# A change to a kernel

A Trainium2 kernel in raw Bass. Each change is traced through the code before it is run; then its result is given, and at the end why.

## The inputs

From the reference program:

~~~python
D_MODEL = 1024
BATCH = 1
SEQ = 256
DEPTH = 2
HEAD_DIM = 64
ROPE_THETA = 500000.0
ROT_DIM = HEAD_DIM // 4
GRID_W = 64
EPS = 1e-6
NEG_INF = -1e30
QBLK = 128
A_HEADS = 3 * D_MODEL // (4 * HEAD_DIM)
A_WIDTH = A_HEADS * HEAD_DIM
A_PATTERNS = ((128, 1), (512, 4), (2048, 16))
B_GROUP_DIM = 64
B_GROUPS = D_MODEL // (4 * B_GROUP_DIM)
B_WIDTH = B_GROUPS * B_GROUP_DIM
B_CHUNK = 128
EVEN_IN = 3 * A_WIDTH + 2 * B_WIDTH
C_HEADS = D_MODEL // (2 * HEAD_DIM)
C_Q_RANK = D_MODEL // 4
C_KV_RANK = D_MODEL // 8
C_NOPE = HEAD_DIM
C_ROPE = HEAD_DIM // 2
C_V = HEAD_DIM
D_HEADS = D_MODEL // (2 * HEAD_DIM)
D_KV_HEADS = 2
D_GROUP = D_HEADS // D_KV_HEADS
D_THETA = 10000.0
ODD_IN = C_Q_RANK + C_KV_RANK + C_ROPE + (D_HEADS + 2 * D_KV_HEADS) * HEAD_DIM
N_EXPERTS = 16
EC_FACTOR = 2
EXPERT_FF = 512
N_Q_HEADS = 8
N_KV_HEADS = 2
GROUP = N_Q_HEADS // N_KV_HEADS
WINDOW = 128
ATTN_BLOCK = WINDOW
Q_WIDTH = N_Q_HEADS * HEAD_DIM
KV_WIDTH = N_KV_HEADS * HEAD_DIM
def setup_inputs(seed=0):
    out = dict(first_inputs(seed))
    for name, value in second_inputs(seed + 1).items():
        if name != "x":
            out[name + "_2"] = value
    return out
def setup_inputs(seed=0):
    import zlib
    import numpy as np
    out = dict(_drawn_inputs(seed))
    spreads = {}
    factors = {'even_gmlp_norm': 2.966,
     'even_b_spatial': 2.881,
     'odd_cq_norm': 8.0,
     'odd_ckv_norm': 8.0,
     'odd_dq_norm': 8.0,
     'odd_dk_norm': 8.0,
     'norm_ffn1_2': 4.677,
     'norm_mix_2': 3.495,
     'norm_ffn2_2': 5.541,
     'attn_sinks_2': 18.126,
     'conv_ln_g_2': 22.343,
     'conv_ln_b_2': 23.126,
     'gate_a_b_2': 51.319,
     'gate_x_b_2': 33.801,
     'norm_final_2': 22.141,
     'conv_b_b_2': 8.0,
     'lru_conv_b_2': 4.944,
     'rel_bias_2': 3.226}
    for name, (base, spread) in spreads.items():
        noise = np.random.default_rng([zlib.crc32(name.encode()), seed]).standard_normal(out[name].shape)
        drawn = base * np.exp(spread * noise) if base else spread * noise
        out[name] = jnp.asarray(drawn.astype(out[name].dtype))
    for name, factor in factors.items():
        out[name] = (out[name] * factor).astype(out[name].dtype)
    return out
~~~

## The kernel

This version passes the check below. Parts that the changes do not touch are left out, as marked.

~~~python
from contextlib import ExitStack
import concourse.bass as bass
import numpy as np
from concourse import mybir
F32 = mybir.dt.float32
F32R = mybir.dt.float32r
ACT = mybir.ActivationFunctionType
ALU = mybir.AluOpType
AX = mybir.AxisListType
P = 128
T = 256
NT = T // P
D = 1024
KD = D // P
SLOT = 4096
RING = 6
EPS, LN_EPS = 1e-6, 1e-5
OFF = -1e30
E, CAP = 16, 32
GRP = P // CAP
FF = 2816
FT = FF // P
UNITS = 3 * FT
UNIT = SLOT // 4
SPLIT = 4
HD = 64
A_HEADS, C_HEADS, G_HEADS, S_HEADS = 12, 8, 8, 8
# ... lines 28 to 34 left out
START, N_SLOTS = {}, 0
# ... lines 36 to 44 left out
    at, out = 0, {}
# ... lines 46 to 51 left out
SPAN = 512
def build(nc, stream, ahead, params, consts, buckets, final_rows, x_in, out):
    ctx = ExitStack()
    with ctx:
        def sb(name, shape, dt=F32):
            return ctx.enter_context(nc.sbuf_tensor(name, shape, dt))
        def sem(name):
            return ctx.enter_context(nc.semaphore(name))
# ... lines 60 to 62 left out
        xn = sb("xn", [P, NT, D])
# ... lines 64 to 71 left out
        stat = sb("stat", [P, 256])
        ones = sb("ones", [E, T])
        bank = [ctx.enter_context(nc.psum_tensor(f"bank{i}", [P, 512], F32)) for i in range(8)]
        spread = nc.dram_tensor("spread", [8, SPAN], F32)
# ... lines 76 to 81 left out
        W = work
# ... lines 83 to 94 left out
        act_hi, act_lo = part("act_hi", work_base, 3072, [2, T]), part("act_lo", work_base, 3584, [2, T])
        unit_hi, unit_lo = part("unit_hi", work_base, 5632, [SPLIT, UNIT]), part("unit_lo", work_base, 9728, [SPLIT, UNIT])
        few_hi, few_lo = part("few_hi", cat_base, 0, [2, UNIT]), part("few_lo", work_base, 12312, [2, UNIT])
# ... lines 98 to 102 left out
        x_loaded = sem("x_loaded")
        slot_in = [sem(f"slot_in{i}") for i in range(RING)]
# ... lines 105 to 111 stand in the diff
        xn_done = [sem("xn0_done"), sem("xn1_done")]
        turned = sem("turned")
        turn_out = [sem("turn_out_act"), sem("turn_out_dve")]
        turn_src = sem("turn_src")
        proj_done = [sem("proj0_done"), sem("proj1_done")]
        proj_free = [sem("proj0_free"), sem("proj1_free")]
# ... lines 118 to 143 left out
        scattered = sem("scattered")
        scatter_added = sem("scatter_added")
# ... lines 146 to 149 left out
        unit_used = sem("unit_used")
# ... lines 151 to 174 left out
        final_in = sem("final_in")
# ... lines 176 to 188 left out
        def step(eng, ins):
            ins.then_inc(dve_step, 1)
            dve_steps[0] += 1
            eng.wait_ge(dve_step, dve_steps[0])
# ... lines 193 to 279 left out
        pcur = region(12288, (T,))
        ybuf = region(12544, (D,))
# ... lines 282 to 293 left out
        TURNS, TURN_AT = [], {}
        for name, groups in (("n0", norm_groups(0)), ("a", A_GROUPS), ("cat_a", gated_group()), ("n1", norm_groups(1)),
                             ("n2", norm_groups(2)), ("c1", C1_GROUPS), ("c2", C2_GROUPS), ("c3", C3_GROUPS),
                             ("n3", norm_groups(3)), ("n4", norm_groups(4)), ("n5", norm_groups(5)),
                             ("s1", S1_GROUPS), ("cat_s", cat_groups(2)), ("n6", norm_groups(6)),
                             ("n7", norm_groups(7)), ("n8", norm_groups(8)), ("n9", norm_groups(9))):
            TURN_AT[name] = (len(TURNS), len(TURNS) + len(groups))
            TURNS += groups
        SPLIT_TURNS = ("n0", "cat_a", "n2", "n4", "cat_s", "n6", "n7", "n9")
        TURN_DONE, totals = [], {}
        for name, (first, end) in TURN_AT.items():
# ... lines 305 to 308 left out
        def turn_pe(pe, name, lo=0, hi=None):
            first, end = TURN_AT[name]
            for g in range(first + lo, end if hi is None else first + hi):
                if g >= 4:
                    pe.wait_ge(*TURN_DONE[g - 4])
                for src, at, rows, cols in TURNS[g][0]:
                    out = bank[g % 4][0:rows, at:at + cols]
                    if name == "s1" and g == end - 1:
                        last = nc.tensor.matmul(out, src, flip, start=True, stop=True)
                    else:
                        last = nc.tensor.transpose(out, src, ident)
                last.then_inc(turned, 1)
        def turn_evac(eng, which, name):
            for g in range(*TURN_AT[name]):
# ... lines 323 to 325 left out
                for dst, (rows, at, n), gain in TURNS[g][1]:
                    src = bank[g % 4][0:rows, at:at + n]
# ... lines 328 to 335 left out
        def split_evac(eng, which, name, j):
# ... lines 337 to 341 left out
            low = cat_lo if name.startswith("cat") else norm_lo
            for kk in range(2):
                k = 2 * j + kk
                src, high = bank[g % 4][:, kk * T:(kk + 1) * T], hT_hi[:, k, :]
# ... lines 346 to 354 left out
        def turns_out(eng, name):
            first, end = TURN_AT[name]
# ... lines 357 to 362 left out
        def down_unit(f):
            return min(3 * f + 4, UNITS - 1)
        PASS = 8
        PASS_UNITS = 3 * PASS
        STAGE_UNITS = {"a_in": 24, "a_out": 8, "c_in": 12, "c_out": 8, "ffn0": UNITS, "s_out": 8, "ffn1": UNITS,
                       "ffn2": UNITS, "r_out": 8, "ffn3": UNITS}
        def slot_end(name, u):
# ... lines 370 to 375 stand in the diff
            LOW_BASE[name] = sum(low_count(i, STAGE_UNITS[i] - 1) for i in LOW_BASE)
        def raw_unit(name, u):
            return slot(START[name] + u // 4)[:, (u % 4) * UNIT:(u % 4 + 1) * UNIT]
# ... lines 379 to 392 stand in the diff
            n = START[name] + u // 4
            v.wait_ge(hi_done, UNIT_BASE[name] + u + 1 + PASS_UNITS * it)
            low = nc.vector.tensor_tensor(low_buf(name, u), raw_unit(name, u), high_buf(name, u).bitcast(F32),
                                          ALU.subtract)
            low.then_inc(slot_used[n % RING] if slot_end(name, u) else lo_done, 1)
        def high_ready(pe, name, u, it=0):
            pe.wait_ge(hi_done, UNIT_BASE[name] + u + 1 + PASS_UNITS * it)
        def low_ready(pe, name, u, it=0):
# ... lines 401 to 405 left out
        PROJ, PROJ_AT = [], {}
        SPLIT_PROJ = {"a_in": "n0", "a_out": "cat_a", "c_in": "n2", "c_out": "cat_c", "s_out": "cat_s", "r_out": None}
        TURNED_FROM = {"cat_a": 3, "cat_c": 4, "cat_s": 2}
        def left_ready(pe, name, j):
# ... lines 410 to 414 left out
            else:
                pe.wait_ge(*TURN_DONE[TURN_AT[turns][0] + j - TURNED_FROM.get(turns, 0)])
        def plain(n, width, last=True):
# ... lines 418 to 422 left out
        def stage(name, items):
# ... lines 424 to 439 left out
        def split_stage(m):
            for name in SPLIT_PROJ:
                first, end = PROJ_AT[name]
# ... lines 443 to 448 left out
        def freed(m, t):
            return sum(1 for i in range(m + 1) if i not in UNCOUNTED and not (i in LAST_ADDS and (t == 1 or split_stage(i)[0] in TAILS)))
# ... lines 451 to 464 left out
        def split_proj_pe(pe, name, after=None):
            first, end = PROJ_AT[name]
            left_lo = norm_lo if name in ("a_in", "c_in") else cat_lo
            for m in range(first, end):
# ... lines 469 to 492 left out
                for j in range(4):
# ... lines 494 to 511 left out
                    mm.then_inc(unit_used, 1)
                    if after is not None:
                        after(m - first, j)
        def split_proj(eng, which, name, dst=None, midway=None, after=None, among=None, evac=None):
# ... lines 516 to 537 left out
        def proj_out(eng, m, t):
            if split_stage(m):
                name, c = split_stage(m)
                eng.wait_ge(unit_used, UNIT_BASE[name] + 4 * c + 4)
# ... lines 542 to 546 left out
        def proj_copy_one(eng, m, t, dst, scalar=None):
            proj_out(eng, m, t)
            src = proj_bank(m, t)[:, 0:PROJ[m][4]]
            if len(dst.shape) == 3:
                src = src.rearrange("p (h c) -> p h c", h=dst.shape[1])
            if t == 0 or scalar:
                nc.scalar.activation(dst, src, ACT.Copy).then_inc(proj_free[t], 1)
            else:
                nc.vector.tensor_copy(dst, src).then_inc(proj_free[t], 1)
        def proj_copy(eng, name, t, dst):
            first, end = PROJ_AT[name]
            for m in range(first, end):
                proj_copy_one(eng, m, t, dst(m - first))
        def projected(eng, name):
            m = PROJ_AT[name][1] - 1
            eng.wait_ge(proj_free[0], freed(m, 0))
            eng.wait_ge(proj_free[1], freed(m, 1))
        def residual_add(v, name):
            first, end = PROJ_AT[name]
            for m in range(first, end):
# ... lines 567 to 636 stand in the diff
        HEADS = {
            "a": [(qkA[h // 2][half_rows(h), :], qkA[6 + h // 2][half_rows(h), :],
# ... lines 639 to 652 left out
        def pair_stat(g, what):
            at = 20 * (g % 3) + 4 * ("top", "sums", "sink", "sink_exp", "rsum").index(what)
# ... lines 655 to 675 left out
        def weigh_pe(pe, name, i):
            g, heads = PAIR_AT[name] + i, HEADS[name][2 * i:2 * i + 2]
            ge(pe, cat_low, g - 1)
            for s in range(NT):
                for hh in range(2):
                    if s == 0:
                        pe.wait_ge(probsT_done, 2 * g + hh + 1)
                    at = hh * NT * T + s * T
                    mm = nc.tensor.matmul(bank[2 + g % 2][64 * hh:64 * hh + 64, 0:T], heads[hh][2](s),
                                          PROBS_T[name][:, g % 2, at:at + T], start=(s == 0), stop=(s == NT - 1),
                                          skip_group_check=True)
# ... lines 687 to 799 left out
        def rope(v, items, half, signal=None, at=TMP, scratch=W):
# ... lines 801 to 843 left out
                nc.vector.tensor_tensor(gate_v, gate_v, pc("gmlp").unsqueeze(1).to_broadcast([P, NT, 256]),
                                        ALU.mult).then_inc(gating_in, 1)
# ... lines 846 to 908 left out
        C_IN = PROJ_AT["c_in"][0]
# ... lines 910 to 1052 left out
        def moe_pe(pe, l, n0):
# ... lines 1054 to 1079 left out
            def group(g, first):
                seen = 4 * l + g
                later = 0 if first else 32 * (g - 1)
                for e in range(GRP):
# ... lines 1084 to 1096 left out
                    for half, n in enumerate((na, nb)):
                        w = weights(half, n).rearrange("p (k m c) -> p k m c", k=4, m=2)
                        for kk in range(4):
                            for j in range(4):
                                mm = nc.tensor.matmul(bank[4 + e % 2][32 * j:32 * j + 32, 0:256],
# ... lines 1102 to 1104 left out
                                                      skip_group_check=True)
# ... lines 1106 to 1109 left out
                    pe.wait_ge(expert_act, 4 * seen + e + 1)
                    nc.tensor.transpose(bank[6][:, 0:P], act_e[:, e % 2, :], ident).then_inc(expert_turned, 1)
                    pe.wait_ge(expert_actT, 4 * seen + e + 1)
                    w = weights(2, nd).rearrange("p (j c) -> p j c", j=4)
                    if e >= 1:
                        pe.wait_ge(y_out[0], 4 * seen + e)
                        pe.wait_ge(y_out[1], 4 * seen + e)
                    for j in range(4):
                        for i in range(4):
                            mm = nc.tensor.matmul(bank[7][32 * i:32 * i + 32, 0:256],
                                                  actT_e[:, e % 2, j * CAP:(j + 1) * CAP],
                                                  w[:, j, i * 256:(i + 1) * 256], start=(j == 0), stop=(j == 3),
                                                  skip_group_check=True)
# ... lines 1123 to 1127 left out
                if first:
                    pe.wait_ge(route_act, a + 2)
# ... lines 1130 to 1140 stand in the diff
                pe.wait_ge(scatter_added, 4 * l + g)
                gather_pe(pe, lambda t: pick_g[:, t, :])
                pe.wait_ge(hcur_out[0], 4 * l + 1 + g)
                pe.wait_ge(hcur_out[1], 4 * l + 1 + g)
                group(g, False)
        def hcur_act(act, l, q, g=0):
            act.wait_ge(gathered, 8 * l + 1 + 2 * g)
            for k in range(4):
                last = nc.scalar.activation(hcur[:, k, :], bank[0][:, k * P:(k + 1) * P], ACT.Copy,
                                            scale=gains[:, q, k:k + 1])
            last.then_inc(hcur_out[0], 1)
        def moe_act(act, l, n0):
# ... lines 1153 to 1160 left out
            def others():
                act.wait_ge(route_pe, s + 4)
                nc.scalar.activation(pcur, bank[0][:, 0:T], ACT.Copy)
                nc.scalar.activation(putT[:, 1, :], bank[0][:, T:2 * T], ACT.Copy).then_inc(route_act, 1)
            def group(g, first):
                seen = 4 * l + g
                for e in range(GRP):
                    nd = moe_slots(n0, e, first)[2]
                    act.wait_ge(expert_gu, 4 * seen + e + 1)
                    nc.scalar.activation(silu_e[:, e % 2, :], bank[4 + e % 2][:, 0:P], ACT.Silu).then_inc(expert_silu, 1)
                    if e == 0:
                        act.wait_ge(scattered, seen + 1)
                    if first and e == 2:
                        act.wait_ge(ahead_used, AHEAD * (l + 1))
                    else:
                        act.wait_ge(slot_used[nd % RING], nd // RING + 1 + (0 if first else 2 * (g - 1)))
                    for i in range(2):
                        last = nc.scalar.activation(ybuf[32 * e:32 * e + 32, i * 256:(i + 1) * 256],
                                                    bank[7][32 * i:32 * i + 32, 0:256], ACT.Copy)
                    last.then_inc(y_out[0], 1)
                    if first and e == 1:
                        others()
                    if first and e == 2 and l == 1:
                        act.dma_start(W[:, 0:D], bass.AP(tensor=final_rows.tensor, offset=0, ap=[[0, P], [1, D]]))\
                           .then_inc(final_in, 16)
# ... lines 1186 to 1189 left out
        def hcur_dve(v, l, q, g=0):
            v.wait_ge(gathered, 8 * l + 2 + 2 * g)
            for k in range(4, KD):
                last = nc.vector.tensor_scalar(hcur[:, k, :], bank[1][:, (k - 4) * P:(k - 3) * P], gains[:, q, k:k + 1],
                                               None, ALU.mult)
            last.then_inc(hcur_out[1], 1)
        def moe_dve(v, l, n0):
# ... lines 1197 to 1207 left out
            src, dst = scan_a, scan_b
            for _ in range(CAP // 8):
                step(v, nc.vector.max(top8, src))
                step(v, nc.vector.match_replace(dst, top8, src, -1.0))
                src, dst = dst, src
# ... lines 1213 to 1215 left out
            nc.vector.tensor_scalar(placed, placed, -1.0, None, ALU.add).then_inc(route_dve, 1)
# ... lines 1217 to 1225 left out
            for t in range(NT):
                last = nc.vector.tensor_tensor(pickg[:, t, :].rearrange("p (e c) -> p e c", e=E),
                                               pick[:, t, :].rearrange("p (e c) -> p e c", e=E),
                                               aff[:, t, :].unsqueeze(2).to_broadcast([P, E, CAP]), ALU.mult)
            last.then_inc(route_dve, 1)
            def others():
# ... lines 1232 to 1238 stand in the diff
                    v.wait_ge(expert_silu, 4 * seen + e + 1)
                    nc.vector.tensor_tensor(act_e[:, e % 2, :], silu_e[:, e % 2, :], bank[4 + e % 2][:, P:2 * P],
                                            ALU.mult).then_inc(expert_act, 1)
                    v.wait_ge(expert_turned, 4 * seen + e + 1)
                    nc.vector.tensor_copy(actT_e[:, e % 2, :], bank[6][:, 0:P]).then_inc(expert_actT, 1)
                    if e == 0:
                        v.wait_ge(scattered, seen + 1)
                    if first and e == 2:
                        v.wait_ge(ahead_used, AHEAD * (l + 1))
                    else:
                        v.wait_ge(slot_used[nd % RING], nd // RING + 1 + (0 if first else 2 * (g - 1)))
                    for i in range(2, 4):
                        last = nc.vector.tensor_copy(ybuf[32 * e:32 * e + 32, i * 256:(i + 1) * 256],
                                                     bank[7][32 * i:32 * i + 32, 0:256])
# ... lines 1253 to 1268 stand in the diff
            with pool.Fori(1, E // GRP) as g:
                pool.wait_ge(scattered, 4 * l + g + 1)
# ... lines 1271 to 1284 stand in the diff
                        pe.wait_ge(*TURN_DONE[turns + k // 2])
                    nc.tensor.matmul(out, high[:, k, :], hT_hi[:, k, :], start=(k == 0), stop=False)
                    nc.tensor.matmul(out, high[:, k, :], norm_lo[:, k, :], start=False, stop=False)
                low_ready(pe, name, u, it)
                for k in range(KD):
                    mm = nc.tensor.matmul(out, low[:, k, :], hT_hi[:, k, :], start=False, stop=(k == KD - 1))
                mm.then_inc(unit_used, 1)
            def gate_up(f, it=0):
                if f >= 4:
                    pe.wait_ge(ffn_act, base + f - 3 + PASS * it)
                hidden(f, gate_unit(f), 0, it)
# ... lines 1296 to 1326 stand in the diff
            gate_up(1)
            down(0)
            with pe.Fori(0, 2) as it:
# ... lines 1330 to 1336 left out
        def ffn_act_engine(act, i):
            base, name = FT * i, f"ffn{i}"
            def tile(f, it=0):
# ... lines 1340 to 1343 left out
                act.wait_ge(unit_used, UNIT_BASE[name] + up_unit(f) + 1 + PASS_UNITS * it)
# ... lines 1345 to 1356 left out
        def ffn_dve(v, i):
            base, name = FT * i, f"ffn{i}"
            def tile(f, it=0):
# ... lines 1360 to 1364 left out
                if f >= 2:
                    v.wait_ge(unit_used, UNIT_BASE[name] + down_unit(f - 2) + 1 + PASS_UNITS * it)
                up = bank[4 + f % 4][:, T:2 * T]
                nc.vector.tensor_tensor(act_f[:, f % 2, :], silu_f[:, f % 2, :], up, ALU.mult).then_inc(ffn_product, 1)
                nc.vector.tensor_tensor(act_hi[:, f % 2, :], silu_f[:, f % 2, :], up, ALU.mult).then_inc(ffn_product, 1)
# ... lines 1370 to 1376 left out
            with v.Fori(0, 2) as it:
                for f in range(2, 2 + PASS):
# ... lines 1379 to 1393 stand in the diff
        def tap_parts(c, j):
            return glu[:, c, j:j + T], conv_s[c], convw[:, c, j:j + 1]
        def s_mix_pe(pe):
            n0 = START["s_in"]
            places = [(n0, 0, P), (n0, 2 * P, 3 * P), (n0 + 1, 0, P), (n0 + 1, 2 * P, 3 * P)]
# ... lines 1399 to 1439 left out
        def s_mix_act(act):
            n0 = START["s_in"]
# ... lines 1442 to 1462 left out
            nc.scalar.activation(vS[:, :, :].rearrange("p a b -> p (a b)"), bank[7][:, 0:T], ACT.Copy).then_inc(v_out, 1)
            turn_evac(act, 0, "s1")
            attend_act(act, "s")
            def conv_silu():
# ... lines 1467 to 1474 left out
                for j in (2, 3):
                    act.wait_ge(silu_done, j - 1)
                    nc.scalar.activation(hT_hi[:, 2 * j:2 * j + 2, :], silu_s[:, 2 * j - 4:2 * j - 2, :],
                                         ACT.Copy).then_inc(turn_hi, 1)
            split_proj(act, 0, "s_out", midway=conv_silu)
        def s_mix_dve(v):
            v.wait_ge(x_ready, 4)
# ... lines 1482 to 1501 left out
            nc.vector.scalar_tensor_tensor(spread_sb, bank[0][0:8, :], HD ** 0.5, off_mask, ALU.mult,
                                           ALU.add).then_inc(spread_ready, 1)
# ... lines 1504 to 1516 left out
            taps(112, 114)
            turn_evac(v, 1, "s1")
# ... lines 1519 to 1524 stand in the diff
            for t in range(NT):
                last = nc.vector.bn_stats(stat[:, 136 + 6 * t:142 + 6 * t], conv_bank[t][:, :])
            step(v, last)
            for t in range(NT):
                last = nc.vector.bn_aggr(stat[:, 148 + 2 * t:150 + 2 * t], stat[:, 136 + 6 * t:142 + 6 * t])
            step(v, last)
            nc.vector.tensor_scalar(stat[:, 80:84], stat[:, 148:152], LN_EPS, None, ALU.add).then_inc(power_in, 1)
            v.wait_ge(power_out, POWERS["ln"] + 1)
# ... lines 1533 to 1544 left out
        def r_mix_pe(pe):
            n0 = START["r_in"]
# ... lines 1547 to 1621 left out
        def r_mix_dve(v):
# ... lines 1623 to 1644 left out
            for g in range(4):
# ... lines 1646 to 1652 left out
                for i in range(2 * LW):
                    j, k = i // 2, 2 * g + i % 2
                    src = pad_r[:, k, j:j + T]
# ... lines 1656 to 1672 left out
            nc.vector.scalar_tensor_tensor(tnh, spare, 1.0, tnh, ALU.add, ALU.mult).then_inc(rec_dve, 1)
# ... lines 1674 to 1691 left out
            split_low(v, "r_out", 1)
# ... lines 1693 to 1695 left out
            output_low(2)
# ... lines 1697 to 1702 stand in the diff
        def _(sp):
# ... lines 1704 to 1726 left out
            def load_ahead(l):
                sp.wait_ge(x_ready, l + 1)
# ... lines 1729 to 1732 left out
            marks = [START["moe0"] + RING, START["moe1"] + RING]
            refills(RING, marks[0])
            load_ahead(0)
# ... lines 1736 to 1742 stand in the diff
        @block.scalar
        def _(act):
            def norm(p, q):
                norm_act(act, p, f"n{q}")
                if f"n{q}" not in SPLIT_TURNS:
                    turn_evac(act, 0, f"n{q}")
# ... lines 1749 to 1751 left out
            norm(1, 1)
            moe_act(act, 0, START["moe0"])
            norm(2, 2)
# ... lines 1755 to 1762 stand in the diff
            act.dma_start(off_mask, buckets[32:40, :]).then_inc(bucket_in, 16)
            norm(6, 5)
            s_mix_act(act)
            norm(7, 6)
            ffn_act_engine(act, 1)
            norm(8, 7)
            ffn_act_engine(act, 2)
            norm(9, 8)
            r_mix_act(act)
            r_gates_act(act)
            act.wait_ge(*X_SOURCE[10])
            act.dma_start(W[:, 0:D], bass.AP(tensor=final_rows.tensor, offset=D, ap=[[0, P], [1, D]]))\
               .then_inc(final_in, 16)
            norm(10, 9)
            ffn_act_engine(act, 3)
            norm_act(act, 11)
        @block.vector
        def _(v):
            nc.vector.memset(ones[:, :], 1.0).then_inc(scattered, 1)
            norm_dve(v, 0, 0)
            v.wait_ge(const_in, 32)
            a_mix_dve(v)
            norm_dve(v, 1, 1)
            moe_dve(v, 0, START["moe0"])
            norm_dve(v, 2, 2)
# ... lines 1788 to 1795 stand in the diff
            norm_dve(v, 7, 6)
            ffn_dve(v, 1)
            norm_dve(v, 8, 7)
            ffn_dve(v, 2)
            norm_dve(v, 9, 8)
# ... lines 1801 to 1817 stand in the diff
            norm_pe(pe, 0)
            a_mix_pe(pe)
            norm_pe(pe, 1)
            moe_pe(pe, 0, START["moe0"])
# ... lines 1822 to 1837 left out
def rope_table(pos, width, theta):
    half = width // 2
# ... lines 1840 to 1843 left out
def constant_columns():
# ... lines 1845 to 1851 left out
    count = sum(((gap % d == 0) & (np.abs(gap) // d <= w // (2 * d))).astype(np.int64)
# ... lines 1853 to 1897 left out
        w, at = s[n].reshape(P, KD, 512), 0
# ... lines 1899 to 1967 left out
~~~

## The check

Each version is built for the chip and then run in the instruction-level simulator with its race detector on. The run must end, and the outputs must be finite and agree with the reference within bounds. A version can fail by a data race, a semaphore race, a deadlock, NaN or inf, wrong values, a read of memory that it has not written, or a refusal by the build. The simulator fills memory that was never written with NaN and refuses most reads of bytes that still belong to an earlier tile.

## Change 1, to the kernel above

~~~diff
--- before.py
+++ after.py
@@ -105,7 +105,10 @@
         slot_used = [sem(f"slot_used{i}") for i in range(RING)]
         x_ready = sem("x_ready")
         x_half = sem("x_half")
+        x_part = sem("x_part")
         tail_done = sem("tail_done")
+        scatter_part = sem("scatter_part")
+        z_done = sem("z_done")
         sq_done = sem("sq_done")
         power_in = sem("power_in")
         power_out = sem("power_out")
@@ -370,6 +373,7 @@
             return u % 4 == 3 or u == STAGE_UNITS[name] - 1
         def low_count(name, u):
             return sum(1 for i in range(u + 1) if not slot_end(name, i))
+        FOLLOWS_UNITS = ("ffn1", "ffn2", "ffn3")
         UNIT_BASE, LOW_BASE = {}, {}
         for name in STAGE_UNITS:
             UNIT_BASE[name] = sum(STAGE_UNITS[i] for i in UNIT_BASE)
@@ -379,14 +383,14 @@
         def depth(name):
             return 2 if name == "r_out" else SPLIT
         def high_buf(name, u):
-            return (few_hi if name == "r_out" else unit_hi)[:, u % depth(name), :]
+            return few_hi[:, u % 2, :] if name == "r_out" else unit_hi[:, (UNIT_BASE[name] + u) % SPLIT, :]
         def low_buf(name, u):
-            return (few_lo if name == "r_out" else unit_lo)[:, u % depth(name), :]
+            return few_lo[:, u % 2, :] if name == "r_out" else unit_lo[:, (UNIT_BASE[name] + u) % SPLIT, :]
         def split_high(act, name, u, it=0):
             n = START[name] + u // 4
             if u % 4 == 0:
                 act.wait_ge(slot_in[n % RING], 16 * (n // RING + 1) + 16 * it)
-            if u >= depth(name):
+            if u >= depth(name) or name in FOLLOWS_UNITS:
                 act.wait_ge(unit_used, UNIT_BASE[name] + u - depth(name) + 1 + PASS_UNITS * it)
             nc.scalar.activation(high_buf(name, u), raw_unit(name, u), ACT.Copy).then_inc(hi_done, 1)
         def split_low(v, name, u, it=0):
@@ -567,70 +571,157 @@
                 for t in range(NT):
                     early = m == end - 1 and t == 0 and name in TAILS
                     if early:
-                        v.wait_ge(tail_done, TAILS.index(name) + 1)
+                        v.wait_ge(tail_done, TAIL_AT[name])
                     else:
                         proj_out(v, m, t)
                     xs = x[:, t, (m - first) * 512:(m - first + 1) * 512]
                     add = nc.vector.tensor_tensor(xs, proj_bank(m, t)[:, :], xs, ALU.add)
                     if early:
-                        add.then_inc(x_half, 1)
+                        add.then_inc(x_part, 1)
                     else:
                         add.then_inc(x_ready if m == end - 1 and t == 1 else proj_free[t], 1)
         X_SOURCE = [(x_loaded, 16), (x_ready, 1), (scatter_added, 4), (x_ready, 2), (scatter_added, 8), (x_ready, 3),
                     (x_ready, 4), (x_ready, 5), (x_ready, 6), (x_ready, 7), (x_ready, 8), (x_ready, 9)]
         TAILS = ["a_out", "c_out", "ffn0", "s_out", "ffn1", "ffn2", "ffn3"]
-        X_HALF = {1: 1, 3: 2, 6: 3, 7: 4, 8: 5, 9: 6, 11: 7}
+        PARTS, TAIL_AT, count, tails = {}, {}, 0, 0
+        for p, name in ((1, "a_out"), (2, "moe0"), (3, "c_out"), (4, "moe1"), (6, "ffn0"), (7, "s_out"), (8, "ffn1"),
+                        (9, "ffn2"), (10, "r_out"), (11, "ffn3")):
+            if name.endswith("_out"):
+                first, end = PROJ_AT[name]
+                PARTS[p] = [(proj_free[0], freed(first, 0)), (proj_free[1], freed(first, 1))]
+                if name in TAILS:
+                    count, tails = count + 1, tails + 1
+                    PARTS[p].append((x_part, count))
+                    TAIL_AT[name] = tails
+                else:
+                    PARTS[p].append((proj_free[0], freed(end - 1, 0)))
+            else:
+                count += 12 if name.startswith("moe") else 3
+                PARTS[p] = [(x_part, count - 2), (x_part, count - 1), (x_part, count)]
+                if name.startswith("ffn"):
+                    TAIL_AT[name] = tails + 1
+                    tails += 3
+        PARTS[0] = [X_SOURCE[0]] * 3
         POWERS = {name: i for i, name in enumerate(
-            ["n0", "gmlp", "n1", "n2", "latents", "heads_q", "heads_k", "n3", "f0", "n4", "n5", "ln", "n6", "n7", "n8", "n9", "f1"])}
-        SS, MS, RS = 64, 66, 68
+            ["n0", "gmlp", "n1", "n2", "latents", "heads_q", "heads_k", "n3", "f0", "n5", "ln", "n6", "n7", "n8", "n9", "f1"])}
+        SS, MS, RS = 64, 68, 70
+        HALVES = [(0, slice(0, 512)), (1, slice(0, 512)), (0, slice(512, 1024)), (1, slice(512, 1024))]
+        SQUARES = [4 * p for p in range(12)]
         STAGE_AFTER = {"n2": "c_in", "n4": "ffn0", "n6": "ffn1", "n7": "ffn2", "n9": "ffn3"}
         EARLY = 2
         def norm_act(act, p, name=None):
-            act.wait_ge(*((x_half, X_HALF[p]) if p in X_HALF else X_SOURCE[p]))
-            squares = W[:, 13824:13824 + D]
-            nc.scalar.activation(squares, x[:, 0, :], ACT.Square, accum_out=stat[:, SS:SS + 1]).then_inc(sq_done, 1)
-            if name in STAGE_AFTER:
-                act.wait_ge(*X_SOURCE[p])
+            scratch = W[:, 0:1024] if p == 10 else W[:, 13824:14848]
+            if STAGE_AFTER.get(name) in FOLLOWS_UNITS:
                 for u in range(EARLY):
                     split_high(act, STAGE_AFTER[name], u)
+            for i in range(3):
+                t, cols = HALVES[i]
+                act.wait_ge(*PARTS[p][i])
+                if i == 2:
+                    act.wait_ge(sq_done, SQUARES[p] + 1)
+                nc.scalar.activation(scratch[:, 512 * (i % 2):512 * (i % 2) + 512], x[:, t, cols], ACT.Square, scale=D ** -0.5,
+                                     accum_out=stat[:, SS + i:SS + i + 1]).then_inc(sq_done, 1)
+            if STAGE_AFTER.get(name) not in (None, *FOLLOWS_UNITS):
+                act.wait_ge(*X_SOURCE[p])
+                split_high(act, STAGE_AFTER[name], 0)
             if name is not None:
                 act.wait_ge(power_out, POWERS[name] + 1)
-                nc.scalar.activation(xn[:, 0, :], x[:, 0, :], ACT.Copy, scale=stat[:, RS:RS + 1]).then_inc(xn_done[0], 1)
+                xn_act(act, RS)
+                if STAGE_AFTER.get(name) not in (None, *FOLLOWS_UNITS):
+                    split_high(act, STAGE_AFTER[name], 1)
+        def xn_act(act, at, src=None):
+            for half in range(2):
+                cols = slice(512 * half, 512 * half + 512)
+                nc.scalar.activation(xn[:, 0, cols], (x[:, 0, :] if src is None else src)[:, cols], ACT.Copy,
+                                     scale=stat[:, at:at + 1]).then_inc(xn_done[0], 1)
+        def xn_dve(v, at, src=None):
+            for half in range(2):
+                cols = slice(512 * half, 512 * half + 512)
+                nc.vector.tensor_scalar(xn[:, 1, cols], (x[:, 1, :] if src is None else src)[:, cols],
+                                        stat[:, at + 1:at + 2], None, ALU.mult).then_inc(xn_done[1], 1)
         def power_pool(pool, name, src, dst, w):
             pool.wait_ge(power_in, POWERS[name] + 1)
             nc.gpsimd.tensor_tensor(stat[:, dst:dst + w], stat[:, src:src + w], cc("half")[:, 0:w],
                                     ALU.pow).then_inc(power_out, 1)
         def norm_root(v, p, name):
             v.wait_ge(*X_SOURCE[p])
-            nc.vector.tensor_tensor_reduce(xn[:, 1, :], x[:, 1, :], x[:, 1, :], 1.0, 0.0, ALU.mult, ALU.add,
-                                           stat[:, SS + 1:SS + 2]).then_inc(sq_done, 1)
-            v.wait_ge(sq_done, 2 * (p + 1))
-            nc.vector.tensor_scalar(stat[:, MS:MS + 2], stat[:, SS:SS + 2], 1.0 / D, EPS, ALU.mult,
-                                    ALU.add).then_inc(power_in, 1)
+            nc.vector.tensor_tensor_reduce(xn[:, 1, 512:1024], x[:, 1, 512:1024], x[:, 1, 512:1024], 1.0 / D, 0.0,
+                                           ALU.mult, ALU.add, stat[:, SS + 3:SS + 4]).then_inc(sq_done, 1)
+            v.wait_ge(sq_done, SQUARES[p] + 4)
+            nc.vector.scalar_tensor_tensor(stat[:, MS:MS + 2], stat[:, SS:SS + 2], EPS, stat[:, SS + 2:SS + 4], ALU.add,
+                                           ALU.add).then_inc(power_in, 1)
             v.wait_ge(power_out, POWERS[name] + 1)
         def norm_dve(v, p, q):
+            stage = STAGE_AFTER.get(f"n{q}")
             norm_root(v, p, f"n{q}")
-            nc.vector.tensor_scalar(xn[:, 1, :], x[:, 1, :], stat[:, RS + 1:RS + 2], None, ALU.mult).then_inc(xn_done[1], 1)
-            if f"n{q}" in STAGE_AFTER:
+            xn_dve(v, RS)
+            if stage is not None and stage not in FOLLOWS_UNITS:
                 for u in range(EARLY):
-                    split_low(v, STAGE_AFTER[f"n{q}"], u)
+                    split_low(v, stage, u)
             if f"n{q}" not in SPLIT_TURNS:
                 turn_evac(v, 1, f"n{q}")
+        def ahead_low(v, stage):
+            for u in range(EARLY):
+                split_low(v, stage, u)
+        zs = [W[:, 1024:2048], W[:, 4096:5120]]
+        ZX, ZZ, ZM, ZR = 80, 84, 88, 104
+        def double_norm_act(act):
+            scratch = [W[:, 13824:14336], W[:, 14336:14848]]
+            order = [("x", 0), ("z", 0), ("x", 1), ("z", 1), ("x", 2), ("z", 2), ("x", 3)]
+            for n, (what, i) in enumerate(order):
+                t, cols = HALVES[i]
+                if what == "x":
+                    act.wait_ge(*(PARTS[4][i] if i < 3 else X_SOURCE[4]))
+                    src, at = x[:, t, cols], ZX + i
+                else:
+                    act.wait_ge(z_done, i + 1)
+                    src, at = zs[t][:, cols], ZZ + i
+                if n >= 2:
+                    act.wait_ge(sq_done, SQUARES[4] + n - 1)
+                nc.scalar.activation(scratch[n % 2], src, ACT.Square, scale=D ** -0.5,
+                                     accum_out=stat[:, at:at + 1]).then_inc(sq_done, 1)
+            split_high(act, "ffn0", 0)
+            act.wait_ge(power_out, POWERS["f0"] + 1)
+            xn_act(act, ZR + 2, zs[0])
+            split_high(act, "ffn0", 1)
+        def weighted_part(v, i):
+            t, cols = HALVES[i]
+            if i == 0:
+                v.wait_ge(final_in, 16)
+            nc.vector.tensor_tensor(zs[t][:, cols], x[:, t, cols], W[:, cols], ALU.mult).then_inc(z_done, 1)
+        def double_norm_dve(v):
+            v.wait_ge(scatter_added, 8)
+            v.wait_ge(z_done, 4)
+            nc.vector.tensor_tensor_reduce(xn[:, 1, 512:1024], zs[1][:, 512:1024], zs[1][:, 512:1024], 1.0 / D, 0.0,
+                                           ALU.mult, ALU.add, stat[:, ZZ + 3:ZZ + 4]).then_inc(sq_done, 1)
+            v.wait_ge(sq_done, SQUARES[4] + 8)
+            nc.vector.scalar_tensor_tensor(stat[:, ZM:ZM + 2], stat[:, ZX:ZX + 2], EPS, stat[:, ZX + 2:ZX + 4], ALU.add,
+                                           ALU.add)
+            step(v, nc.vector.tensor_tensor(stat[:, ZM + 2:ZM + 4], stat[:, ZZ:ZZ + 2], stat[:, ZZ + 2:ZZ + 4], ALU.add))
+            nc.vector.scalar_tensor_tensor(stat[:, ZM + 2:ZM + 4], stat[:, ZM:ZM + 2], EPS, stat[:, ZM + 2:ZM + 4], ALU.mult,
+                                           ALU.add).then_inc(power_in, 1)
+            v.wait_ge(power_out, POWERS["f0"] + 1)
+            xn_dve(v, ZR + 2, zs[1])
+            for u in range(EARLY):
+                split_low(v, "ffn0", u)
+        def restore_pool(pool):
+            pool.wait_ge(power_out, POWERS["f0"] + 1)
+            for t in range(NT):
+                last = nc.gpsimd.tensor_scalar(x[:, t, :], zs[t], stat[:, ZR + t:ZR + t + 1], None, ALU.mult)
+            last.then_inc(x_ready, 1)
         def norm_pe(pe, q):
-            pe.wait_ge(xn_done[0], q + 1)
-            pe.wait_ge(xn_done[1], q + 1)
-            turn_pe(pe, f"n{q}")
+            for half in range(2):
+                pe.wait_ge(xn_done[0], 2 * q + half + 1)
+                pe.wait_ge(xn_done[1], 2 * q + half + 1)
+                turn_pe(pe, f"n{q}", 2 * half, 2 * half + 2)
             if f"n{q}" not in SPLIT_TURNS:
                 turns_out(pe, f"n{q}")
-        def final_norm(v, p, i):
-            norm_root(v, p, f"f{i}")
-            v.wait_ge(final_in, 16 * (i + 1))
+        def final_norm(v):
+            norm_root(v, 11, "f1")
+            v.wait_ge(final_in, 32)
             for t in range(NT):
-                last = nc.vector.scalar_tensor_tensor(x[:, t, :], x[:, t, :], stat[:, RS + t:RS + t + 1],
-                                                      W[:, 0:D], ALU.mult, ALU.mult)
-                if i == 1 and t == 0:
-                    last.then_inc(x_half, 1)
-            last.then_inc(x_ready, 1)
+                nc.vector.scalar_tensor_tensor(x[:, t, :], x[:, t, :], stat[:, RS + t:RS + t + 1], W[:, 0:D], ALU.mult,
+                                               ALU.mult).then_inc(x_ready if t else x_half, 1)
         def half_rows(h):
             return slice(64 * (h % 2), 64 * (h % 2) + 64)
         band = cc("band")
@@ -1130,11 +1221,11 @@
                     pe.wait_ge(route_dve, d + 6)
                 pe.wait_ge(y_out[0], 4 * seen + 4)
                 pe.wait_ge(y_out[1], 4 * seen + 4)
-                for t in range(NT):
-                    for half in range(2):
-                        mm = nc.tensor.matmul(bank[2 * t + half][:, :], pcur[:, t * P:(t + 1) * P],
-                                              ybuf[:, half * 512:(half + 1) * 512], start=True, stop=True)
-                mm.then_inc(scattered, 1)
+                for i in range(4):
+                    half, t = divmod(i, 2)
+                    mm = nc.tensor.matmul(bank[2 * t + half][:, :], pcur[:, t * P:(t + 1) * P],
+                                          ybuf[:, half * 512:(half + 1) * 512], start=True, stop=True)
+                    mm.then_inc(scattered if i == 3 else scatter_part, 1)
             group(0, True)
             with pe.Fori(1, E // GRP) as g:
                 pe.wait_ge(staged, 3 * l + g)
@@ -1232,7 +1323,7 @@
                 v.wait_ge(route_pe, s + 5)
                 nc.vector.tensor_copy(putT[:, 2:4, :].rearrange("p a b -> p (a b)"),
                                       bank[1][:, :]).then_inc(route_dve, 1)
-            def group(g, first):
+            def group(g, first, weighted=False):
                 seen = 4 * l + g
                 for e in range(GRP):
                     nd = moe_slots(n0, e, first)[2]
@@ -1253,16 +1344,24 @@
                     last.then_inc(y_out[1], 1)
                     if first and e == 1:
                         others()
-                v.wait_ge(scattered, seen + 2)
-                for t in range(NT):
-                    for half in range(2):
-                        xs = x[:, t, half * 512:(half + 1) * 512]
-                        last = nc.vector.tensor_tensor(xs, bank[2 * t + half][:, :], xs, ALU.add)
-                last.then_inc(scatter_added, 1)
+                for i in range(4):
+                    t, cols = HALVES[i]
+                    if i == 3:
+                        v.wait_ge(scattered, seen + 2)
+                    else:
+                        v.wait_ge(scatter_part, 12 * l + 1 + i + 3 * g)
+                    xs = x[:, t, cols]
+                    nc.vector.tensor_tensor(xs, bank[2 * t + i // 2][:, :], xs,
+                                            ALU.add).then_inc(scatter_added if i == 3 else x_part, 1)
+                    if weighted and l == 1:
+                        weighted_part(v, i)
             group(0, True)
-            with v.Fori(1, E // GRP) as g:
+            with v.Fori(1, E // GRP - l) as g:
                 hcur_dve(v, l, q, g)
                 group(g, False)
+            if l == 1:
+                hcur_dve(v, l, q, E // GRP - 1)
+                group(E // GRP - 1, False, True)
         def moe_pool(pool, l):
             pool.wait_ge(route_act, 2 * l + 2)
             pool.wait_ge(route_dve, 6 * l + 6)
@@ -1271,14 +1370,15 @@
                 for t in range(NT):
                     nc.gpsimd.tensor_copy(pick_g[:, t, :], W[:, bass.ds(g * P + 8192 + 512 * t, P)])
                 nc.gpsimd.tensor_copy(pcur, W[:, bass.ds(g * T + 10240, T)]).then_inc(staged, 1)
+        NEXT_FFN = {"ffn1": "ffn2"}
         FFN_TURNS = {"ffn0": "n4", "ffn1": "n6", "ffn2": "n7", "ffn3": "n9"}
         def ffn_pe(pe, i):
             base, name = FT * i, f"ffn{i}"
             turns = TURN_AT[FFN_TURNS[name]][0]
             def hidden(f, u, at, it):
                 out = bank[4 + f % 4][:, at:at + T]
-                high = unit_hi[:, u % SPLIT, :].rearrange("p (k c) -> p k c", k=KD)
-                low = unit_lo[:, u % SPLIT, :].rearrange("p (k c) -> p k c", k=KD)
+                high = high_buf(name, u).rearrange("p (k c) -> p k c", k=KD)
+                low = low_buf(name, u).rearrange("p (k c) -> p k c", k=KD)
                 high_ready(pe, name, u, it)
                 for k in range(KD):
                     if u == 0 and k % 2 == 0:
@@ -1296,31 +1396,30 @@
                 hidden(f, up_unit(f), T, it)
             def down(f, it=0):
                 u = down_unit(f)
+                high, low = high_buf(name, u), low_buf(name, u)
                 high_ready(pe, name, u, it)
                 pe.wait_ge(ffn_act, base + f + 1 + PASS * it)
                 if f == FT - 1:
                     low_ready(pe, name, u, it)
-                    for j in range(4):
-                        t, half = j // 2, j % 2
-                        for left, right in ((act_hi, unit_hi), (act_lo, unit_hi), (act_hi, unit_lo)):
-                            mm = nc.tensor.matmul(bank[j][:, :], left[:, f % 2, t * P:(t + 1) * P],
-                                                  right[:, u % SPLIT, half * 512:(half + 1) * 512], start=False,
-                                                  stop=(right is unit_lo), skip_group_check=True)
-                        if j == 1:
-                            mm.then_inc(tail_done, 1)
-                    mm.then_inc(unit_used, 1)
+                    for i in range(4):
+                        half, t = divmod(i, 2)
+                        for left, right in ((act_hi, high), (act_lo, high), (act_hi, low)):
+                            mm = nc.tensor.matmul(bank[2 * t + half][:, :], left[:, f % 2, t * P:(t + 1) * P],
+                                                  right[:, half * 512:(half + 1) * 512], start=False,
+                                                  stop=(right is low), skip_group_check=True)
+                        mm.then_inc(unit_used if i == 3 else tail_done, 1)
                     return
                 for j in range(4):
                     t, half = j // 2, j % 2
                     for left in (act_hi, act_lo):
                         nc.tensor.matmul(bank[j][:, :], left[:, f % 2, t * P:(t + 1) * P],
-                                         unit_hi[:, u % SPLIT, half * 512:(half + 1) * 512],
+                                         high[:, half * 512:(half + 1) * 512],
                                          start=(f == 0 and left is act_hi), stop=False, skip_group_check=True)
                 low_ready(pe, name, u, it)
                 for j in range(4):
                     t, half = j // 2, j % 2
                     mm = nc.tensor.matmul(bank[j][:, :], act_hi[:, f % 2, t * P:(t + 1) * P],
-                                          unit_lo[:, u % SPLIT, half * 512:(half + 1) * 512], start=False,
+                                          low[:, half * 512:(half + 1) * 512], start=False,
                                           stop=False, skip_group_check=True)
                 mm.then_inc(unit_used, 1)
             gate_up(0)
@@ -1379,15 +1478,17 @@
                     tile(f, it)
             for f in range(2 + 2 * PASS, FT):
                 tile(f)
-            for t in range(NT):
-                if t == 0:
-                    v.wait_ge(tail_done, TAILS.index(name) + 1)
+            if NEXT_FFN.get(name):
+                ahead_low(v, NEXT_FFN[name])
+            for i in range(4):
+                t, cols = HALVES[i]
+                if i == 3:
+                    v.wait_ge(unit_used, UNIT_BASE[name] + UNITS)
                 else:
-                    v.wait_ge(unit_used, UNIT_BASE[name] + UNITS)
-                for half in range(2):
-                    xs = x[:, t, half * 512:(half + 1) * 512]
-                    last = nc.vector.scalar_tensor_tensor(xs, bank[2 * t + half][:, :], 0.5, xs, ALU.mult, ALU.add)
-                last.then_inc(x_ready if t else x_half, 1)
+                    v.wait_ge(tail_done, TAIL_AT[name] + i)
+                xs = x[:, t, cols]
+                nc.vector.scalar_tensor_tensor(xs, bank[2 * t + i // 2][:, :], 0.5, xs, ALU.mult,
+                                               ALU.add).then_inc(x_ready if i == 3 else x_part, 1)
         conv_bank = [bank[4], bank[6]]
         convw = pc("convw").rearrange("p (c j) -> p c j", c=4)
         TAPS = [(c, j) for c in range(4) for j in range(KW)]
@@ -1519,6 +1620,7 @@
             v.wait_ge(rows_in, 32)
             attend_dve(v, "s", lambda i: taps(114 + 5 * i, 119 + 5 * i) if i < 2 else None, norm_conv)
             split_proj(v, 1, "s_out", evac=conv_low)
+            ahead_low(v, "ffn1")
             residual_add(v, "s_out")
         def norm_conv(v):
             v.wait_ge(conv_turned, 1)
@@ -1697,6 +1799,7 @@
             output_low(3)
             for u in range(2, 8):
                 split_low(v, "r_out", u)
+            ahead_low(v, "ffn3")
             residual_add(v, "r_out")
         block = ctx.enter_context(nc.Block())
         @block.sync
@@ -1736,7 +1839,7 @@
             refills(marks[0], marks[1])
             load_ahead(1)
             refills(marks[1], N_SLOTS)
-            for t, (signal, value) in enumerate(((x_half, 8), (x_ready, 10))):
+            for t, (signal, value) in enumerate(((x_half, 1), (x_ready, 10))):
                 sp.wait_ge(signal, value)
                 sp.dma_start(out[t * P:(t + 1) * P, :], x[:, t, :]).then_inc(stored, 16)
             sp.wait_ge(stored, 16 * NT)
@@ -1755,8 +1858,7 @@
             c_mix_act(act)
             norm(3, 3)
             moe_act(act, 1, START["moe1"])
-            norm_act(act, 4)
-            norm(5, 4)
+            double_norm_act(act)
             ffn_act_engine(act, 0)
             act.wait_ge(*X_SOURCE[6])
             act.dma_start(onehot, buckets[0:32, :]).then_inc(bucket_in, 16)
@@ -1788,8 +1890,7 @@
             c_mix_dve(v)
             norm_dve(v, 3, 3)
             moe_dve(v, 1, START["moe1"])
-            final_norm(v, 4, 0)
-            norm_dve(v, 5, 4)
+            double_norm_dve(v)
             ffn_dve(v, 0)
             norm_dve(v, 6, 5)
             s_mix_dve(v)
@@ -1801,17 +1902,19 @@
             r_mix_dve(v)
             norm_dve(v, 10, 9)
             ffn_dve(v, 3)
-            final_norm(v, 11, 1)
+            final_norm(v)
         @block.gpsimd
         def _(pool):
             pool.wait_ge(const_in, 32)
             for name in POWERS:
-                src, dst, w = {"gmlp": (80, 104, 8), "latents": (80, 104, 4), "heads_q": (84, 108, 16), "heads_k": (100, 124, 4), "ln": (80, 104, 4)}.get(name, (MS, RS, 2))
+                src, dst, w = {"gmlp": (80, 104, 8), "latents": (80, 104, 4), "heads_q": (84, 108, 16), "heads_k": (100, 124, 4), "ln": (80, 104, 4), "f0": (ZM, ZR, 4)}.get(name, (MS, RS, 2))
                 power_pool(pool, name, src, dst, w)
                 if name == "n1":
                     moe_pool(pool, 0)
                 if name == "n3":
                     moe_pool(pool, 1)
+                if name == "f0":
+                    restore_pool(pool)
         @block.tensor
         def _(pe):
             pe.wait_ge(const_in, 32)
~~~

### Trace

1. The hunks in order.
- New semaphores `x_part`, `scatter_part`, `z_done`.
- `FOLLOWS_UNITS` is added; `high_buf`/`low_buf` index `unit_hi`/`unit_lo` by `(UNIT_BASE[name] + u) % SPLIT`; `split_high` always waits on `unit_used` for ffn1..3.
- `residual_add`, `PARTS`, `TAIL_AT`, `POWERS` without "n4", `norm_act` in quarters, xn in halves, a double norm for p=4 and 5 with `zs` in W, and a Pool restore of x.
- MoE scatter: PE signals per quarter; DVE adds per quarter and peels the last trip for l=1.
- FFN: the last down unit signals `tail_done` three times; the final adds go by quarters.
- `ahead_low(v, "ffn1")`, `ahead_low(v, "ffn2")` and `ahead_low(v, "ffn3")` are placed before the adds that complete x.
- SP store, the ACT, DVE and Pool bodies follow the new norms.

2. `x_ready` numbering. Increments: a_out 1, c_out 2, Pool restore 3, ffn0 4, s_out 5, ffn1 6, ffn2 7, r_out 8, ffn3 9, final norm 10. `X_SOURCE` holds `(x_ready, 8)` at index 10 and 9 at index 11, and SP waits for 10. The restore stands in for the old first `final_norm`. This agrees.

3. `x_part`. a_out gives 1, moe0 12 (three in each of four groups) for 13, c_out 14, moe1 26, ffn0 29. `PARTS[2]` is 11, 12, 13 and `PARTS[6]` is 27, 28, 29. The only incrementer is DVE, in program order, so these waits hold.

4. `tail_done`. `TAIL_AT`: a_out 1, c_out 2, ffn0 3, s_out 6, ffn1 7, ffn2 10, ffn3 13. PE signals i=0,1,2 of the last down unit, so ffn0 supplies 3, 4, 5 and DVE waits for `TAIL_AT[name] + i`. The a_out, c_out and s_out increments are in lines left out, one each by the old numbering. Closed.

5. MoE adds. `scatter_part` gets 3 per group. For l=1, g=0 DVE waits 13, 14, 15; for g=3, 22, 23, 24, and 24 is the total. `scattered` starts at 1 from the memset; the last wait is 7+2=9 = 1+8. `v.Fori(1, E // GRP - l)` runs g=1,2 for l=1 and the peeled call uses g=3. Counts close.

6. `xn_done`. Two increments per q on each side; `norm_pe` waits `2 * q + half + 1`. q=4 comes from `double_norm_act` and `double_norm_dve`. Closed.

7. `sq_done` totals. Four per norm for p=0..3 make 16; the double norm gives seven from ACT and one from DVE, 24; p=6 starts at `SQUARES[6]` = 24. Totals agree. Does a partial wait name its increment? ACT at i=2 runs `act.wait_ge(sq_done, SQUARES[p] + 1)`, meant for its own first Square. DVE's `tensor_tensor_reduce` also increments `sq_done` and waits only on `X_SOURCE[p]`. At p=0 both engines start from `x_loaded` 16, so either can raise the count to 1, and DVE's does not order the first Square's scratch write before the third's. This is a possible semaphore race, dependent on how the detector treats it.

8. `split_high` for the following stages. `UNIT_BASE`: a_in 0, a_out 24, c_in 32, c_out 44, ffn0 52, s_out 118, ffn1 126, ffn2 192, r_out 258, ffn3 266. For ffn1 u=0 the wait is 126-4+1=123, which is five of the eight s_out units; for ffn2 it is 189. Both are reachable by PE without the next norm.

9. `ahead_low(v, "ffn1")`. DVE waits `hi_done` 127 before the s_out residual add. Can ACT produce it? ACT ends `s_mix_act` with its share of s_out, then `norm(7, 6)`, and `norm_act` now runs the two `split_high` calls ahead of its waits on `PARTS`. No wait on x stands between. Closed.

10. `ahead_low(v, "ffn2")`. DVE waits `hi_done` 193 before the ffn1 final adds. ACT leaves `ffn_act_engine(act, 1)` and enters `norm(8, 7)`, which starts with `split_high`; unit 0 needs `unit_used` 189, unit 1 needs 190. PE reaches these without the adds. Closed.

11. `ahead_low(v, "ffn3")`. In `r_mix_dve` the order is now the r_out `split_low` calls, `ahead_low(v, "ffn3")`, then `residual_add(v, "r_out")`. Its first `split_low` waits `hi_done >= 266 + 0 + 1 = 267`.
ACT's body, untouched here, reads `r_gates_act(act)`, `act.wait_ge(*X_SOURCE[10])`, the `final_in` DMA, then `norm(10, 9)`. The ffn3 `split_high` calls for units 0 and 1 sit inside that `norm_act`.
`X_SOURCE[10]` is `(x_ready, 8)`, and the eighth increment comes from the last add of `residual_add(v, "r_out")`.
So ACT waits for DVE's residual add, and DVE, one call earlier, waits for ACT's split.

12. Could something else supply `hi_done` 267 or `x_ready` 8? `hi_done` is incremented in `split_high`; the stages before ffn3 total 266. The bodies of `r_mix_act` and `r_gates_act` are left out, but the diff does not touch them, and the earlier `norm_act` performed exactly ffn3 units 0 and 1 for "n9" after them. A second split there would already have shifted the counts. `x_ready` stands at 7 after ffn2; the next increment is r_out's. PE's `norm_pe` for q=9 and Pool's power also wait behind this norm. The cycle has no way out, on any schedule.

13. Places past that point. For p=10 the scratch is `W[:, 0:1024]`, while the DMA just issued by ACT writes `W[:, 0:D]` with no wait between: a data race, if it were reached. `ahead_low(v, "ffn3")` also writes `unit_lo` slots 2 and 3 (266 % 4 = 2), W offsets 11776 to 13824. These overlap `few_lo` at 12312 to 14360, and ACT's wait for unit 1 requires only `unit_used` 264, so without ACT's wait for `x_ready` 8 r_out units 6 and 7 may be unread. Both lie beyond the stalled waits.

14. Double norm operands. `restore_pool` uses SBUF tensors only, legal for Pool; the Trainium skill forbids GpSimd access to PSUM and nothing here is in PSUM. `zs` is written by `weighted_part` before `z_done` 1..4, and every reader waits on it directly or through the power. Closed, apart from the same mixed `sq_done` counting as in step 7.

15. Weighing. The cycle at r_out between `hi_done` 267 and `x_ready` 8 is certain on every schedule. The mixed `sq_done` wait comes earlier in the program but is only possible, since its totals are right and it depends on the detector. The forecast is that the run stops in the r_out stage, with ACT waiting on x and DVE on the ffn3 split.

Verdict before the run: it deadlocks (chance of passing: 3 in 100).

### Result

The version failed with a semaphore race.

~~~text
SemaphoreRace: Activation (I-258) waits for semaphore $121 sq_done >= 1, which can be met by DVE (I-12548) (incremented it to 1) and also by Activation (I-253) (incremented it to 2), Activation (I-255) (incremented it to 3): on hardware the wait may pass after either.
~~~

## Trying a fix

Step 7 found it: DVE's `sq_done` increment (I-12548) and Activation's (I-253, I-255) can both satisfy I-258's wait for 1. DVE needs `step` instead. Also mended: step 11's cycle, step 13's overlaps, `ffn_dve`'s missing wait for Pool's restore, and `weighted_part`'s read of x without a wait.

~~~diff
--- before.py
+++ after.py
@@ -607,9 +607,9 @@
         SS, MS, RS = 64, 68, 70
         HALVES = [(0, slice(0, 512)), (1, slice(0, 512)), (0, slice(512, 1024)), (1, slice(512, 1024))]
-        SQUARES = [4 * p for p in range(12)]
+        SQUARES = [3 * p + (1 if p > 5 else 0) for p in range(12)]
         STAGE_AFTER = {"n2": "c_in", "n4": "ffn0", "n6": "ffn1", "n7": "ffn2", "n9": "ffn3"}
         EARLY = 2
         def norm_act(act, p, name=None):
-            scratch = W[:, 0:1024] if p == 10 else W[:, 13824:14848]
+            scratch = W[:, 13824:14848]
             if STAGE_AFTER.get(name) in FOLLOWS_UNITS:
                 for u in range(EARLY):
@@ -646,7 +646,7 @@
         def norm_root(v, p, name):
             v.wait_ge(*X_SOURCE[p])
-            nc.vector.tensor_tensor_reduce(xn[:, 1, 512:1024], x[:, 1, 512:1024], x[:, 1, 512:1024], 1.0 / D, 0.0,
-                                           ALU.mult, ALU.add, stat[:, SS + 3:SS + 4]).then_inc(sq_done, 1)
-            v.wait_ge(sq_done, SQUARES[p] + 4)
+            step(v, nc.vector.tensor_tensor_reduce(xn[:, 1, 512:1024], x[:, 1, 512:1024], x[:, 1, 512:1024], 1.0 / D, 0.0,
+                                                   ALU.mult, ALU.add, stat[:, SS + 3:SS + 4]))
+            v.wait_ge(sq_done, SQUARES[p] + 3)
             nc.vector.scalar_tensor_tensor(stat[:, MS:MS + 2], stat[:, SS:SS + 2], EPS, stat[:, SS + 2:SS + 4], ALU.add,
                                            ALU.add).then_inc(power_in, 1)
@@ -687,4 +687,5 @@
         def weighted_part(v, i):
             t, cols = HALVES[i]
+            v.wait_ge(*(PARTS[4][i] if i < 3 else X_SOURCE[4]))
             if i == 0:
                 v.wait_ge(final_in, 16)
@@ -693,7 +694,7 @@
             v.wait_ge(scatter_added, 8)
             v.wait_ge(z_done, 4)
-            nc.vector.tensor_tensor_reduce(xn[:, 1, 512:1024], zs[1][:, 512:1024], zs[1][:, 512:1024], 1.0 / D, 0.0,
-                                           ALU.mult, ALU.add, stat[:, ZZ + 3:ZZ + 4]).then_inc(sq_done, 1)
-            v.wait_ge(sq_done, SQUARES[4] + 8)
+            step(v, nc.vector.tensor_tensor_reduce(xn[:, 1, 512:1024], zs[1][:, 512:1024], zs[1][:, 512:1024], 1.0 / D, 0.0,
+                                                   ALU.mult, ALU.add, stat[:, ZZ + 3:ZZ + 4]))
+            v.wait_ge(sq_done, SQUARES[4] + 7)
             nc.vector.scalar_tensor_tensor(stat[:, ZM:ZM + 2], stat[:, ZX:ZX + 2], EPS, stat[:, ZX + 2:ZX + 4], ALU.add,
                                            ALU.add)
@@ -1481,4 +1482,6 @@
             if NEXT_FFN.get(name):
                 ahead_low(v, NEXT_FFN[name])
+            if name == "ffn0":
+                v.wait_ge(*X_SOURCE[5])
             for i in range(4):
                 t, cols = HALVES[i]
@@ -1800,6 +1803,6 @@
             for u in range(2, 8):
                 split_low(v, "r_out", u)
+            residual_add(v, "r_out")
             ahead_low(v, "ffn3")
-            residual_add(v, "r_out")
         block = ctx.enter_context(nc.Block())
         @block.sync
~~~

Only Activation now raises `sq_done`: three per norm and seven in the double norm, 19 before p=6 and 37 at the end, as `SQUARES` gives. The r_out adds no longer wait for `hi_done` 267, and their last wait covers the reads of `few_lo`. The added waits name DVE's own counts or Pool's `x_ready` 3, so they close no cycle. The remaining risk is an overlap of `zs` or the early scratch with buffers in left-out lines. Chance of passing: 66 in 100.

The patched version passed the check.

The run confirms the patch as a whole, in the simulator and not on a chip. It cures the race: the partial wait now counts Activation's own Squares. The other hunks were not tested alone. It gives up the ffn3 lows before the r_out adds and the separate scratch at p=10. Activation still waits for all of x before `norm(10, 9)`, so the quarter waits gain no overlap there. Moving that wait and the DMA behind the norm is the other place to mend; the scratch and the early ffn3 lows would then both have to be kept off `few_lo`.

## Why change 1 failed

The deciding rule, in line with the message: an increment that a wait did not count races with it when it can stand in for what the wait counted and is ordered neither after the wait nor after the increments that the wait counted. Here the wait counted DVE's increment, and Activation's two were ordered after neither. Before the change the only printed wait on `sq_done` was DVE's for `2 * (p + 1)`. It needed both increments of every norm so far, so neither could stand in for the other.

On a chip the early pass would let the third Square write `scratch` columns 0:512 before the first is known complete. No printed line reads that scratch, each Square has its own `accum_out` column, and DVE waits for the whole total. The Trainium skill gives ScalarE a strict FIFO queue. So this failure looks like a checker objection only.

The trace in hindsight. Step 7 found the very wait, both engines and the shared `x_loaded` start, then called it "a possible semaphore race, dependent on how the detector treats it". Step 15 ranked it below the later cycle. The check lists a semaphore race as a failure, and `SQUARES[p] + 1` makes one at the first norm, long before r_out; matching totals do not help a partial count.

The cycle of steps 11 and 12 follows from the printed code, but no run reached it. The patched version lacks it, since `ahead_low(v, "ffn3")` now follows `residual_add(v, "r_out")`. That move and the restored scratch also remove the overlaps of step 13.

Step 14 closed too early. `weighted_part` reads x straight after the add on the same engine without a wait, which the Trainium skill says can be stale. Step 14 also did not ask what orders Pool's write of x before DVE's ffn0 add; no printed line of the failing version does. The patched version has a wait at both places, though no run showed either fault.

To carry over. When a change adds a wait for part of a count on a semaphore that two engines increment, ask whether the other engine can supply that part while its increment is ordered neither after the wait nor after the increments meant to meet it; a correct total does not settle it. Rank such a wait by where it first runs, ahead of a later certain deadlock.
